# A change to a kernel

A Trainium2 kernel in raw Bass. Each change is traced through the code before it is run; then its result is given, and at the end why.

## The inputs

From the reference program:

~~~python
D_MODEL = 1024
BATCH = 1
SEQ = 256
DEPTH = 2
CTX_LEN = 256
GRID_W = 64
HEAD_DIM = 64
ROPE_THETA = 10000.0
EPS = 1e-6
NEG_INF = -1e30
D_FF = 2816
N_BRANCH = 4
BRANCH_W = 256
WA_Q_HEADS = 4
WA_KV_HEADS = 2
WA_WINDOW = 128
WA_BLOCK = 128
NA_HEADS = 4
NA_ROWS = 8
NA_COLS = 16
NA_QCOLS = 16
NA_KCOLS = 32
GA_Q_HEADS = 4
GA_KV_HEADS = 2
GA_BLOCK = 128
SSM_HEADS = 4
SSM_HEAD_DIM = 64
SSM_GROUPS = 2
SSM_STATE = 128
SSM_CONV = 5
SSM_CHUNK = 128
SSM_INNER = SSM_HEADS * SSM_HEAD_DIM
SSM_CONV_CH = SSM_INNER + 2 * SSM_GROUPS * SSM_STATE
IN_SIZES = (WA_Q_HEADS * HEAD_DIM, WA_KV_HEADS * HEAD_DIM, WA_KV_HEADS * HEAD_DIM,
            NA_HEADS * HEAD_DIM, NA_HEADS * HEAD_DIM, NA_HEADS * HEAD_DIM,
            GA_Q_HEADS * HEAD_DIM, GA_KV_HEADS * HEAD_DIM, GA_KV_HEADS * HEAD_DIM,
            SSM_INNER, SSM_CONV_CH, 2 * SSM_HEADS,
            N_BRANCH * D_MODEL)
kernel_name = 'hybrid_flow_backbone'
~~~

The reference program's inputs, by name, type and shape:

~~~text
x: float32 [1, 256, 1024]
c: float32 [1, 1024]
ctx: float32 [1, 256, 1024]
c_ctx: float32 [1024]
w_mod: float32 [2, 1024, 9216]
b_mod: float32 [2, 9216]
norm_ffn1: float32 [2, 1024]
ffn1_w_gate: float32 [2, 1024, 2816]
ffn1_w_up: float32 [2, 1024, 2816]
ffn1_w_down: float32 [2, 2816, 1024]
norm_mix: float32 [2, 1024]
w_in: float32 [2, 1024, 6920]
b_gate: float32 [2, 4096]
attn_sink: float32 [2, 4]
na_rpb: float32 [2, 4, 15, 31]
qk_norm_q: float32 [2, 64]
qk_norm_k: float32 [2, 64]
ssm_conv_w: float32 [2, 5, 768]
ssm_conv_b: float32 [2, 768]
ssm_dt_bias: float32 [2, 2, 4]
ssm_a_log: float32 [2, 2, 4]
ssm_d: float32 [2, 4]
ssm_norm: float32 [2, 256]
w_branch: float32 [2, 4, 256, 1024]
w_out: float32 [2, 1024, 1024]
norm_ffn2: float32 [2, 1024]
ffn2_w_gate: float32 [2, 1024, 2816]
ffn2_w_up: float32 [2, 1024, 2816]
ffn2_w_down: float32 [2, 2816, 1024]
final_norm: float32 [1024]
~~~

## The kernel

This version passes the check below. Parts that the changes do not touch are left out, as marked.

~~~python
from contextlib import ExitStack
import numpy as np
import concourse.bass as bass
from concourse import mybir
F32 = mybir.dt.float32
F32R = mybir.dt.float32r
ALU = mybir.AluOpType
ACT = mybir.ActivationFunctionType
AX_X = mybir.AxisListType.X
P = 128
LAYERS = 2
D = 1024
DC = D // P
LAT, CTX = 256, 256
TOK = LAT + CTX
FF = 2816
HD = 64
# ... lines 18 to 20 left out
SCALE = HD ** -0.5
# ... lines 22 to 26 left out
MOD_CHUNKS = 9 * DC
AQ, AK, AV, BQ, BK, BV, CQ, CK, CV, Z, XS, SB_, SC_ = 0, 2, 3, 4, 6, 8, 10, 12, 13, 14, 16, 18, 20
# ... lines 29 to 42 left out
V_BMOD, V_NORM, V_BGATE = 0, 72, 96
V_CONVW, V_CONVB, V_SNORM, V_QG, V_KG, V_FIN = 0, 30, 36, 38, 39, 40
PACK2 = 48
CONST_COLS = {}
# ... lines 47 to 57 left out
        lo, hi = CONST_COLS[name]
# ... lines 59 to 93 left out
class Signal:
# ... lines 95 to 97 left out
    def done(self, ins, step=None):
        ins.then_inc(self.sem, self.by)
        self.count += self.by
        self.values[self.name, step] = self.count
    def mark(self, step):
        self.values[self.name, step] = self.count
    def wait(self, eng, step):
        eng.wait_ge(self.sem, self.values.get((self.name, step), self.by))
class Unit:
    def __init__(self, kind, rows, dmas):
# ... lines 108 to 121 stand in the diff
    units, first = [], {}
    def stage(name, n, kind, rows, dmas=1):
        first[name] = len(units)
        units.extend(Unit(kind, rows, dmas) for _ in range(n))
    for l in range(LAYERS):
        if l == 0:
            stage("mod", MOD_FIRST, "mod", DC)
        for ffn in (1, 2):
            if ffn == 2:
                stage(("in", l), IN_CHUNKS, "product", DC)
                stage(("gates", l), EARLY, "product", DC)
                for d in range(DC):
# ... lines 134 to 147 stand in the diff
        count[unit.slot] += 16 * unit.dmas
        unit.loaded = count[unit.slot]
        unit.product = products
        products += unit.kind == "product"
    return units, first
def build(nc, values, x, c, ctx_tokens, c_ctx, w_mod, b_mod, norm_ffn1, ffn1_w_gate, ffn1_w_up, ffn1_w_down,
# ... lines 154 to 156 left out
    units, first = plan_units()
    product_units = [u for u, unit in enumerate(units) if unit.kind == "product"]
    ffn_weights = {1: (ffn1_w_gate, ffn1_w_up, ffn1_w_down), 2: (ffn2_w_gate, ffn2_w_up, ffn2_w_down)}
    with ExitStack() as ctx:
        def sb(name, shape, dt=F32, where=ctx):
            return where.enter_context(nc.sbuf_tensor(name, shape, dt))
        def signal(name, by=1):
            return Signal(nc, ctx, name, values, by)
        X = sb("X", [P, DC, TOK])
        h_hi = sb("h_hi", [P, DC, TOK], F32R)
        h_lo = sb("h_lo", [P, DC, TOK], F32R)
        raw = [sb(f"raw{s}", [P, SLOT_ROWS, P]) for s in range(SLOTS)]
        w_hi = [sb(f"w_hi{s}", [P, SLOT_ROWS, P], F32R) for s in range(2)]
        w_lo = [sb(f"w_lo{s}", [P, SLOT_ROWS, P], F32R) for s in range(2)]
# ... lines 171 to 177 left out
        mod = sb("mod", [P, MOD_CHUNKS, 2])
        gain = sb("gain", [P, 3, DC, 2])
        rstd = sb("rstd", [P, TOK])
        wa = sb("wa", [P, 2, TOK])
        wb = sb("wb", [P, 2, TOK])
# ... lines 183 to 191 left out
        gatev = sb("gatev", [P, 3, DC, 2])
# ... lines 193 to 206 left out
            inner_hi = sb("inner_hi", [P, 8, TOK], F32R, region)
            inner_lo = sb("inner_lo", [P, 8, TOK], F32R, region)
        with ExitStack() as region:
            Q = sb("Q", [P, 8, TOK], F32, region)
# ... lines 211 to 228 left out
        bank = [ctx.enter_context(nc.psum_tensor(f"bank{b}", [P, TOK], F32)) for b in range(8)]
        def const(name):
            lo, hi = CONST_COLS[name]
            return cst[:, lo:hi]
# ... lines 233 to 235 left out
        unit_done = ctx.enter_context(nc.semaphore("unit_done"))
        hi_made = ctx.enter_context(nc.semaphore("hi_made"))
        lo_made = ctx.enter_context(nc.semaphore("lo_made"))
        hi_used = ctx.enter_context(nc.semaphore("hi_used"))
# ... lines 240 to 243 left out
        added = ctx.enter_context(nc.semaphore("added"))
# ... lines 245 to 257 left out
        start_copied = signal("start_copied")
        cond_ready = signal("cond_ready")
# ... lines 260 to 265 stand in the diff
        h_hi_made = signal("h_hi_made")
        h_made = signal("h_made")
# ... lines 268 to 356 left out
        def streams(n):
            return range(n // LAT)
        inner_first = {}
        n_inner = 0
        for l in range(LAYERS):
            for ffn in (1, 2):
                for part, (_, n) in enumerate(PARTS):
                    inner_first[l, ffn, part] = n_inner
                    n_inner += n
        add_first = {}
        n_add = 0
# ... lines 368 to 378 stand in the diff
            if name == "out":
                return (l, 2), tokens(l, "ffn2")
            if name == (2, 2):
# ... lines 382 to 387 stand in the diff
            if name == (1, 2) and d == TURN_AT:
                return [(l, "rest")]
            return [(l + 1, "in")] if name == (2, 2) and d == TURN_AT and l + 1 < LAYERS else []
        @block.sync
        def _(sp):
            def columns(w, l, col, rows=None, row0=0):
                v = w[l].rearrange("(c p) n -> p c n", p=P)
                if rows is not None:
                    v = v[:, row0:row0 + rows, :]
                return v[:, :, bass.ds(col, P)]
            def load(u, i, per, *sources):
                unit = units[u]
                if u >= SLOTS or not isinstance(i, int):
                    old = units[u - SLOTS + per[0]]
                    if old.kind == "mod":
                        sp.wait_ge(unit_done, u - SLOTS + 1 + i * per[0])
                    else:
                        sp.wait_ge(lo_made, old.product - per[1] + 1 + i * per[1])
                for rows, src in sources:
                    sp.dma_start(raw[unit.slot][:, rows[0]:rows[1], :], src).then_inc(loaded[unit.slot], 16)
            def stage(u0, n, source):
                for j in range(SLOTS):
                    load(u0 + j, 0, (0, 0), *source(j))
                turns = (n - SLOTS) // SLOTS
                if turns > 0:
                    with sp.Fori(1, turns + 1) as i:
                        for j in range(SLOTS):
                            load(u0 + j, i, (SLOTS, SLOTS), *source(i * SLOTS + j))
                for j in range(SLOTS * (turns + 1), n):
                    load(u0 + j, 0, (0, 0), *source(j))
            cond_loads.done(sp.dma_start(cond_in[0:DC, :], c.rearrange("a (r c) -> (a r) c", c=P)))
            cond_loads.done(sp.dma_start(cond_in[DC:2 * DC, :], c_ctx.rearrange("(r c) -> r c", c=P)), "all")
            for l in range(LAYERS):
                if l == 0:
                    stage(first["mod"], MOD_FIRST, lambda j: [((0, DC), columns(w_mod, 0, j * P))])
                for ffn in (1, 2):
                    wg, wu, wd = ffn_weights[ffn]
                    if ffn == 2:
# ... lines 426 to 431 left out
                        for d in range(DC):
                            if d + AHEAD < DC:
# ... lines 434 to 440 stand in the diff
                        ahead = extra[2] if extra else 0
                        step = 1 + ahead
                        def turn_loads(i, per):
                            for j in range(4):
                                for q in range(ahead):
                                    load(u0 + step * j + q, i, per, ((0, DC), columns(
                                        w_mod, extra[0], i * (4 * ahead * P) + (extra[1] + ahead * j + q) * P)))
                                load(u0 + step * j + step - 1, i, per,
                                     ((0, DC), columns((wg, wu)[j % 2], l, i * (2 * P) + (c0 + j // 2) * P)))
# ... lines 450 to 456 stand in the diff
            out_stored.wait(sp, 1)
        def split_hi(act, n, i=0, per=(0, 0)):
# ... lines 459 to 462 left out
            if n >= 2:
                act.wait_ge(hi_used, n - 1 + i * per[1])
                act.wait_ge(lo_made, n - 1 + i * per[1])
            act.activation(w_hi[n % 2][:, 0:unit.rows, :], raw[unit.slot][:, 0:unit.rows, :], ACT.Copy).then_inc(hi_made, 1)
        def split_lo(dve, n, i=0, per=(0, 0)):
# ... lines 468 to 471 left out
            if n >= 2:
                dve.wait_ge(unit_done, product_units[n - 2] + 1 + i * per[0])
            dve.tensor_tensor(w_lo[n % 2][:, 0:unit.rows, :], raw[unit.slot][:, 0:unit.rows, :],
                              w_hi[n % 2][:, 0:unit.rows, :].bitcast(F32), ALU.subtract).then_inc(lo_made, 1)
# ... lines 476 to 482 left out
        def at(u0, j, i, step=1):
# ... lines 484 to 489 left out
        for key in sorted(MOD_AT):
# ... lines 491 to 496 left out
        def _(pe):
            def product(u, i, per, *terms):
                unit = units[u]
                s = unit.product % 2
                pe.wait_ge(hi_made, unit.product + 1 + i * per[1])
                for psum, row0, rows, rhs, before in terms:
                    for k in range(rows):
                        if before:
                            before(k)
                        hi, lo = rhs(k)
                        pe.matmul(psum, w_hi[s][:, row0 + k, :], hi, start=(k == 0), stop=False)
                        mm = pe.matmul(psum, w_hi[s][:, row0 + k, :], lo, start=False, stop=False)
                mm.then_inc(hi_used, 1)
                pe.wait_ge(lo_made, unit.product + 1 + i * per[1])
                for psum, row0, rows, rhs, _ in terms:
                    for k in range(rows):
                        mm = pe.matmul(psum, w_lo[s][:, row0 + k, :], rhs(k)[0], start=False, stop=(k == rows - 1))
                mm.then_inc(unit_done, 1)
# ... lines 515 to 529 left out
            def branch_product(l, d, n):
# ... lines 531 to 534 left out
                pe.wait_ge(lo_made, unit.product + 1)
                if d > 0 and d != 6:
                    merged.wait(pe, (l, d - 1 if d < 7 else 5))
                for k in range(4):
                    psum = branch_bank(d, k)[:, 0:n]
# ... lines 540 to 545 left out
                    if k == 3:
                        mm.then_inc(hi_used, 1)
# ... lines 548 to 550 left out
                        branch_done.done(mm, (l, d, k))
                mm.then_inc(unit_done, 1)
# ... lines 553 to 583 stand in the diff
                if j == 0 and m is not None:
                    pe.wait_ge(mod_copied, m)
                for k in range(DC):
                    rows = slice(32 * (k % 4), 32 * (k % 4) + 32)
                    mm = pe.matmul(bank[7][rows, j * P:(j + 1) * P], cact[:, k, :], raw[unit.slot][:, k, :],
                                   start=(k < 4), stop=(k >= 4))
                mm.then_inc(unit_done, 1)
            def turn_modulation(l, portion):
                mod_loads.wait(pe, (l, portion))
                r0, r1, _, _ = PORTIONS[l, portion]
# ... lines 594 to 600 left out
            def up(l, ffn, part, n):
# ... lines 602 to 607 left out
                def body(i):
                    start = 0
                    if part == 0 and isinstance(i, int) and i == 0:
# ... lines 611 to 613 left out
                        for j in range(2):
                            pe.wait_ge(silu_done if j == 0 else inner_made, c0)
# ... lines 616 to 618 left out
                    for j in range(start, 4):
# ... lines 620 to 623 left out
                        if not (isinstance(i, int) and i == 0):
                            read = silu_done if j % 2 == 0 else inner_made
                            pe.wait_ge(read, i * 2 + (c0 + j // 2 - 1))
                        product(*at(u0, j, i, step), (bank[j][:, 0:n], 0, DC, h_rhs(n), None))
                turns(pe, PARTS[part][1] // 2, body)
            def between(l, name, d):
# ... lines 630 to 645 stand in the diff
                if step == "qk":
                    n = in_tokens(l, NORMED[i])
                    if i > 0:
                        act_read.wait(pe, (l, "qk", i - 1))
                    squares.wait(pe, (l, "qk", i))
# ... lines 651 to 724 left out
            for l in range(LAYERS):
                last_layer = l == LAYERS - 1
                if l == 0:
                    cond_ready.wait(pe, "c")
                    cleared.wait(pe, "all")
                    for i in range(MOD_FIRST // 4):
# ... lines 731 to 734 left out
                        for k in start_chunks(i):
                            if k == 0:
                                pack_loads.wait(pe, "all")
                            if k >= 3:
                                start_copied.wait(pe, ("x", k - 3))
# ... lines 740 to 746 stand in the diff
                    down(l, 1, part, TOK)
                u0 = first["in", l]
                for pos, c in enumerate(IN_ORDER):
                    if pos >= 4:
                        projected.wait(pe, (l, IN_ORDER[pos - 4]))
                    if pos == 0:
                        const_loads.wait(pe, "all")
                        pe.wait_ge(inner_made, inner_first[l, 1, 2] + PARTS[2][1])
# ... lines 755 to 819 left out
                for t in range(mixer_turns(last_layer)):
# ... lines 821 to 824 left out
                    for j, idx in enumerate(gates_at(last_layer, t)):
# ... lines 826 to 828 left out
                        if j == 0:
# ... lines 830 to 837 left out
                            if t == last_source + 4:
                                for g in range(2):
                                    squares.wait(pe, (l, "ssm", g))
# ... lines 841 to 843 left out
                for d in range(DC):
# ... lines 845 to 848 left out
                        lo_pass(first["gate", l, j], bank[6][:, 0:n], n)
                    if d == 6:
# ... lines 851 to 861 stand in the diff
                for part in range(len(PARTS)):
                    up(l, 2, part, n)
                    down(l, 2, part, n)
            for t in range(2):
                for half in range(2):
                    for k in range(4 * half, 4 * half + 4):
                        if t == 0:
                            normed.wait(pe, ("final", k))
                        mm = pe.transpose(bank[2 * t + half][:, (k % 4) * P:(k % 4 + 1) * P], X[:, k, t * P:(t + 1) * P], const("ident"))
# ... lines 871 to 893 stand in the diff
                step = step_of(l, ffn, part)
                def body(i):
                    straight = isinstance(i, int)
                    for j in range(4):
                        _, ii, per = at(u0, j, i, step)
# ... lines 899 to 903 left out
                        if j % 2 == 0:
                            act.wait_ge(unit_done, u0 + step * (j + 1) + i * (4 * step))
                            if not (straight and c + 2 * i < 2):
                                act.wait_ge(inner_made, i * 2 + (c - 1))
                            act.activation(wa[:, (j // 2) % 2, 0:n], bank[j][:, 0:n], ACT.Silu).then_inc(silu_done, 1)
# ... lines 909 to 913 left out
            def copy_modulation(done, m):
                act.wait_ge(unit_done, done)
                if not (isinstance(m, int) and m == 0):
                    act.wait_ge(mod_stored, m * 32)
# ... lines 918 to 930 stand in the diff
                    n = in_tokens(l, c)
                    projected.wait(act, (l, c))
# ... lines 933 to 982 left out
            for l in range(LAYERS):
                last_layer = l == LAYERS - 1
                if l == 0:
                    for i in range(MOD_FIRST // 4):
# ... lines 987 to 995 left out
                                                             ACT.Copy), "packs")
                        for k in start_chunks(i):
# ... lines 998 to 1012 stand in the diff
                for pos, c in enumerate(IN_ORDER):
                    n = in_tokens(l, c)
                    split_hi(act, units[u0 + pos].product + 2)
                    act.wait_ge(unit_done, u0 + pos + 1)
                    src = bank[pos % 4][:, 0:n]
                    if XS <= c < XS + 6:
# ... lines 1019 to 1023 left out
                        ins = act.activation(padded[i % 2][:, 0:n // LAT, 2:2 + LAT], src.rearrange("p (s t) -> p s t", t=LAT), ACT.Copy)
                    else:
                        ins = act.activation(chunk(c)[:, 0:n], src, ACT.Silu if c in (Z, Z + 1) else ACT.Copy)
# ... lines 1027 to 1128 left out
                def split_merged(k):
                    merged.wait(act, (l, k))
                    if k == 0:
                        act.wait_ge(unit_done, first["gate", l, DC - 1] + 1)
                    h_hi_made.done(act.activation(h_hi[:, k, 0:n], Q[:, k, 0:n], ACT.Copy), (l, "merged", k))
                for d in range(DC):
# ... lines 1135 to 1138 left out
                    split_hi(act, units[first["branch", l, d]].product + 2)
                for k in range(DC):
# ... lines 1141 to 1151 stand in the diff
                    ins = act.activation(out_rows[:, t, half * 512:(half + 1) * 512], bank[2 * t + half][:, :], ACT.Copy)
                    start_copied.done(ins, ("out", t))
        @block.vector
        def _(dve):
            def link(ins):
                dve_link(dve, ins)
# ... lines 1158 to 1197 stand in the diff
                step = step_of(l, ffn, part)
                def body(i):
                    straight = isinstance(i, int)
                    for j in range(4):
                        _, ii, per = at(u0, j, i, step)
# ... lines 1203 to 1205 left out
                        if j % 2 == 1:
                            dve.wait_ge(unit_done, u0 + step * (j + 1) + i * (4 * step))
# ... lines 1208 to 1210 left out
                            dve.tensor_tensor(wb[:, b, 0:n], bank[j][:, 0:n], wa[:, b, 0:n], ALU.mult).then_inc(inner_made, 1)
                        if j % 2 == 1:
                            dve.wait_ge(inner_hi_made, i * 2 + (c + 1))
                            at_chunk = bass.ds(i * 2 + j // 2, 1)
                            dve.tensor_tensor(inner_lo[:, at_chunk, 0:n], wb[:, b:b + 1, 0:n],
# ... lines 1216 to 1239 stand in the diff
                                           vec1[:, l, V_BMOD + r0:V_BMOD + r1], ALU.add))
                for i in norms:
# ... lines 1242 to 1247 left out
                vectors.wait(dve, (l, portion))
            def prepare(l, step, i):
# ... lines 1250 to 1302 left out
                elif step == "cumtok":
                    link(dve.tensor_scalar(nct[:, :, :], bank[4][:, 0:32].rearrange("p (t r) -> p t r", t=4), -1.0, None, ALU.mult))
                    for j in range(2):
                        ins = dve.tensor_tensor(tct[:, j, :], tot[:, :], nct[:, 2 + j, :], ALU.add)
                    prepared.done(ins, (l, "cumtok", 0))
            start_loads.wait(dve, "all")
            for l in range(LAYERS):
                for g in range(2):
                    for half in range(2):
                        rows = slice(half * HD, (half + 1) * HD)
                        head = 4 * l + 2 * g + half
                        ins = dve.tensor_copy(skip_w[rows, l, g:g + 1], skip_all[rows, head:head + 1])
            link(ins)
            for l in range(LAYERS):
                last_layer = l == LAYERS - 1
# ... lines 1318 to 1333 stand in the diff
                for i in range(2):
                    ins = dve.memset(padded[i][:, :, 0:2], 0.0)
                    ins = dve.memset(padded[i][:, :, 2 + LAT:4 + LAT], 0.0)
# ... lines 1337 to 1440 left out
                for d in range(DC):
# ... lines 1442 to 1445 left out
                    for k in range(4):
# ... lines 1447 to 1449 left out
                        else:
                            dve.wait_ge(unit_done, first["branch", l, d] + 1)
# ... lines 1452 to 1454 left out
                    for k in range(1, 4):
                        merging.wait(dve, (l, d, k))
                        ins = dve.tensor_tensor(Q[:, d, 0:nq], Q[:, d, 0:nq], (gate_slot(d, k) if k < 3 else last_gate(d))[:, 0:nq], ALU.add)
                        if k < 3:
                            link(ins)
                    merged.done(ins, (l, d))
                    split_lo(dve, units[first["branch", l, d]].product + 2)
                for k in range(DC):
# ... lines 1463 to 1474 stand in the diff
        @block.gpsimd
        def _(pool):
# ... lines 1477 to 1484 left out
            def load_modulation(l, portion):
                pool.wait_ge(mod_stored, 32 * portion_fours[l, portion])
                r0, r1, _, _ = PORTIONS[l, portion]
                if portion != "in":
                    mod_turned.wait(pool, (l, "gate" if (l, portion) == (0, "rest") else "in"))
# ... lines 1490 to 1520 left out
            def mixer_transfers(l):
# ... lines 1522 to 1540 left out
                for d in range(DC):
# ... lines 1542 to 1544 left out
                        turned.wait(pool, (l, len(tasks) - 1, 1))
                    else:
# ... lines 1547 to 1552 stand in the diff
            load_modulation(0, "in")
            for l in range(LAYERS):
# ... lines 1555 to 1558 left out
            for key in sorted(MOD_AT):
                l, chunk0, ahead = MOD_AT[key]
                if key == (0, 1, 1):
# ... lines 1562 to 1578 stand in the diff
        'ffn2_w_up', 'ffn2_w_down', 'final_norm']
_OUTS = [((1, LAT, D), 'float32')]
# ... lines 1581 to 1588 left out
    for _ in range(2):
# ... lines 1590 to 1596 left out
~~~

## The check

Each version is built for the chip and then run in the instruction-level simulator with its race detector on. The run must end, and the outputs must be finite and agree with the reference within bounds. A version can fail by a data race, a semaphore race, a deadlock, NaN or inf, wrong values, a read of memory that it has not written, or a refusal by the build. The simulator fills memory that was never written with NaN and refuses most reads of bytes that still belong to an earlier tile.

## Change 1, to the kernel above

~~~diff
--- before.py
+++ after.py
@@ -108,14 +108,19 @@
         self.kind, self.rows, self.dmas = kind, rows, dmas
 SLOTS = 4
 SLOT_ROWS = 8
-PARTS = [(0, 8), (8, 8), (16, 6)]
+PARTS = [(0, 8), (8, 6), (14, 8)]
 MOD_FIRST = 16
 AHEAD = 3
 STORED = 3 * DC
 EARLY = STORED + AHEAD
-MOD_AT = {(0, 1, 0): (0, 16, 1), (0, 1, 1): (0, 32, 1), (0, 1, 2): (0, 48, 2),
-          (0, 2, 0): (1, 0, 1), (0, 2, 1): (1, 16, 1), (0, 2, 2): (1, 32, 1),
-          (1, 1, 0): (1, 44, 1), (1, 1, 2): (1, 60, 1)}
+MOD_AT = {(0, 1, 0): (0, 16, 1), (0, 1, 1): (0, 32, 2), (0, 1, 2): (0, 56, 1),
+          (0, 2, 0): (1, 0, 1), (0, 2, 1): (1, 16, 1), (0, 2, 2): (1, 28, 1),
+          (1, 1, 0): (1, 44, 1), (1, 1, 1): (1, 60, 1)}
+HALVED = [(0, (1, 2)), (0, "out"), (0, (2, 2)), (1, (1, 2))]
+def sweep_halves(l, name):
+    return 2 if (l, name) in HALVED else 1
+def sweep_steps(l, name):
+    return DC * sweep_halves(l, name)
 PORTIONS = {(0, "in"): (0, 2 * DC, (0,), ()), (0, "gate"): (2 * DC, 3 * DC, (), (0,)), (0, "rest"): (3 * DC, 9 * DC, (1, 2), (1, 2)),
             (1, "in"): (0, 3 * DC, (0,), (0,)), (1, "rest"): (3 * DC, 9 * DC, (1, 2), (1, 2))}
 def plan_units():
@@ -134,14 +139,14 @@
                     if d + AHEAD < DC:
                         stage(("gate", l, d + AHEAD), 1, "product", DC)
                     stage(("branch", l, d), 1, "product", DC)
-                stage(("out", l), DC, "product", DC)
+                stage(("out", l), sweep_steps(l, "out"), "product", DC)
             for part, (_, n) in enumerate(PARTS):
                 first["up", l, ffn, part] = len(units)
                 for _ in range(2 * n):
                     if (l, ffn, part) in MOD_AT:
                         units.extend(Unit("mod", DC, 1) for _ in range(MOD_AT[l, ffn, part][2]))
                     units.append(Unit("product", DC, 1))
-                stage(("down", l, ffn, part), DC, "product", n)
+                stage(("down", l, ffn, part), sweep_steps(l, (ffn, part)), "product", n)
     count, products = [0] * SLOTS, 0
     for u, unit in enumerate(units):
         unit.slot = u % SLOTS
@@ -260,6 +265,7 @@
         vectors = signal("vectors")
         squares = signal("squares")
         summed = signal("summed")
+        pooled = signal("pooled")
         sums = signal("sums")
         roots = signal("roots")
         normed = signal("normed")
@@ -368,11 +374,11 @@
         for l in range(LAYERS):
             for step in [(1, 0), (1, 1), (1, 2), "out", (2, 0), (2, 1), (2, 2)]:
                 add_first[l, step] = n_add
-                n_add += DC
+                n_add += sweep_steps(l, step)
         COND_AT = 256 + 2 * PACK2
         def start_chunks(i):
             return range(2 * i, 2 * i + 2)
-        TURN_AT = 5
+        TURN_AT = 6
         def next_norm(l, name):
             if name == (1, 2):
                 return (l, "mix"), TOK
@@ -382,6 +388,10 @@
                 return ((l + 1, 1), TOK) if l + 1 < LAYERS else (("final", 0), LAT)
             return None, 0
         n_roots = {next_norm(l, name)[0]: 3 * l + i for l in range(LAYERS) for i, name in enumerate([(1, 2), "out", (2, 2)])}
+        def norm_vectors(key):
+            return {1: 0, "mix": 1, 2: 2}[key[1]]
+        def stream_cols(st):
+            return slice(st * LAT, (st + 1) * LAT)
         def next_modulation(l, name, d):
             if (l, name, d) == (0, (1, 0), 0):
                 return [(0, "gate")]
@@ -434,7 +444,8 @@
                                 gate_load(first["gate", l, d + AHEAD], 3, d + AHEAD)
                             load(first["branch", l, d], 0, (0, 0),
                                  ((0, DC), w_branch[l].rearrange("k (c p) n -> p (k c) n", p=P)[:, :, d * P:(d + 1) * P]))
-                        stage(first["out", l], DC, lambda j: [((0, DC), columns(w_out, l, j * P))])
+                        for again in range(sweep_halves(l, "out")):
+                            stage(first["out", l] + again * DC, DC, lambda j: [((0, DC), columns(w_out, l, j * P))])
                     for part, (c0, n) in enumerate(PARTS):
                         u0 = first["up", l, ffn, part]
                         extra = MOD_AT.get((l, ffn, part))
@@ -450,7 +461,8 @@
                         turn_loads(0, (0, 0))
                         with sp.Fori(1, n // 2) as i:
                             turn_loads(i, (4 * step, 4))
-                        stage(first["down", l, ffn, part], DC, lambda j: [((0, n), columns(wd, l, j * P, n, c0))])
+                        for again in range(sweep_halves(l, (ffn, part))):
+                            stage(first["down", l, ffn, part] + again * DC, DC, lambda j: [((0, n), columns(wd, l, j * P, n, c0))])
             for t in range(2):
                 start_copied.wait(sp, ("out", t))
                 out_stored.done(sp.dma_start(out[0, t * P:(t + 1) * P, :], out_rows[:, t, :]), t)
@@ -553,31 +565,37 @@
             def first_pair(a, b, n, key, between=None):
                 for u, i, per in (a, b):
                     pe.wait_ge(lo_made, units[u].product + 1 + i * per[1])
-                for step in range(DC + 2):
-                    for which, ((u, _, _), k) in enumerate(((a, step), (b, step - 2))):
-                        if not 0 <= k < DC:
-                            continue
-                        if which == 0:
-                            h_made.wait(pe, (*key, k))
-                        s = units[u].product % 2
-                        psum, hi, lo = bank[which][:, 0:n], h_hi[:, k, 0:n], h_lo[:, k, 0:n]
-                        pe.matmul(psum, w_hi[s][:, k, :], hi, start=(k == 0), stop=False)
-                        mm = pe.matmul(psum, w_hi[s][:, k, :], lo, start=False, stop=False)
-                        if k == DC - 1:
-                            mm.then_inc(hi_used, 1)
-                        mm = pe.matmul(psum, w_lo[s][:, k, :], hi, start=False, stop=(k == DC - 1))
-                        if k == DC - 1:
-                            mm.then_inc(unit_done, 1)
-                            if which == 0 and between:
-                                between()
+                for st in streams(n):
+                    cols = stream_cols(st)
+                    last = st == streams(n)[-1]
+                    for step in range(DC + 2):
+                        if (st, step) == (0, 4) and key != (0, 1) and n > LAT:
+                            sum_squares(key, 1)
+                        for which, ((u, _, _), k) in enumerate(((a, step), (b, step - 2))):
+                            if not 0 <= k < DC:
+                                continue
+                            if which == 0:
+                                h_made.wait(pe, (*key, k, st))
+                            s = units[u].product % 2
+                            psum, hi, lo = bank[which][:, cols], h_hi[:, k, cols], h_lo[:, k, cols]
+                            pe.matmul(psum, w_hi[s][:, k, :], hi, start=(k == 0), stop=False)
+                            mm = pe.matmul(psum, w_hi[s][:, k, :], lo, start=False, stop=False)
+                            if k == DC - 1 and last:
+                                mm.then_inc(hi_used, 1)
+                            mm = pe.matmul(psum, w_lo[s][:, k, :], hi, start=False, stop=(k == DC - 1))
+                            if k == DC - 1 and last:
+                                mm.then_inc(unit_done, 1)
+                                if which == 0 and between:
+                                    between()
             def h_rhs(n):
                 return lambda k: (h_hi[:, k, 0:n], h_lo[:, k, 0:n])
-            def sum_squares(key, n):
-                summed.wait(pe, (key, DC - 2))
-                pe.matmul(bank[6][:, 0:n], const("ones"), wb[:, 1, 0:n], start=True, stop=False)
-                squares.wait(pe, (key, DC - 1))
-                mm = pe.matmul(bank[6][:, 0:n], const("ones"), wa[:, (DC - 1) % 2, 0:n], start=False, stop=True)
-                sums.done(mm, key)
+            def sum_squares(key, st):
+                cols = stream_cols(st)
+                (summed if key == (0, 1) else pooled).wait(pe, (key, DC - 2, st))
+                pe.matmul(bank[6][:, cols], const("ones"), wb[:, 1, cols], start=True, stop=False)
+                squares.wait(pe, (key, DC - 1, st))
+                mm = pe.matmul(bank[6][:, cols], const("ones"), wa[:, (DC - 1) % 2, cols], start=False, stop=True)
+                sums.done(mm, (key, st))
             def modulation(u, i, per, j, m):
                 unit = units[u]
                 pe.wait_ge(loaded[unit.slot], unit.loaded + i * (16 * per[0] // SLOTS))
@@ -630,16 +648,19 @@
                 key, n = next_norm(l, name)
                 for args in next_modulation(l, name, d):
                     turn_modulation(*args)
-                if key and d == DC - 1:
-                    sum_squares(key, n)
+                if key and (l, name) in HALVED and d == DC:
+                    sum_squares(key, 0)
+                if key and (l, name) not in HALVED and d == DC - 1:
+                    sum_squares(key, 0)
             def down(l, ffn, part, n):
                 u0, a0 = first["down", l, ffn, part], add_first[l, (ffn, part)]
                 rows = PARTS[part][1]
                 last = inner_first[l, ffn, part] + rows
-                for d in range(DC):
+                for d in range(sweep_steps(l, (ffn, part))):
                     if a0 + d >= 2:
                         pe.wait_ge(added, a0 + d - 1)
-                    product(u0 + d, 0, (0, 0), (bank[4 + d % 2][:, 0:n], 0, rows, lambda k: (inner_hi[:, k, 0:n], inner_lo[:, k, 0:n]),
+                    cols = stream_cols(d // DC) if (l, (ffn, part)) in HALVED else slice(0, n)
+                    product(u0 + d, 0, (0, 0), (bank[4 + d % 2][:, cols], 0, rows, lambda k: (inner_hi[:, k, cols], inner_lo[:, k, cols]),
                                                 (lambda k: pe.wait_ge(inner_lo_made, last - rows + k + 1)) if d == 0 else None))
                     between(l, (ffn, part), d)
             def prepare(l, step, i):
@@ -740,7 +761,8 @@
                             for t in range(4):
                                 mm = pe.transpose(bank[1 + k % 3][:, t * P:(t + 1) * P], x_in[:, t, k * P:(k + 1) * P], const("ident"))
                             pe_start.done(mm, ("x", k))
-                    sum_squares((0, 1), TOK)
+                    for st in range(2):
+                        sum_squares((0, 1), st)
                     turn_modulation(0, "in")
                 for part in range(len(PARTS)):
                     up(l, 1, part, TOK)
@@ -851,11 +873,12 @@
                         gate_open.wait(pe, (l, STORED + DC - 1))
                     branch_product(l, d, n)
                 u0, a0 = first["out", l], add_first[l, "out"]
-                for d in range(DC):
+                for d in range(sweep_steps(l, "out")):
                     pe.wait_ge(added, a0 + d - 1)
+                    cols = stream_cols(d // DC) if (l, "out") in HALVED else slice(0, n)
                     if d == 0:
                         merged.wait(pe, (l, 6))
-                    product(u0 + d, 0, (0, 0), (bank[4 + d % 2][:, 0:n], 0, DC, h_rhs(n),
+                    product(u0 + d, 0, (0, 0), (bank[4 + d % 2][:, cols], 0, DC, lambda k: (h_hi[:, k, cols], h_lo[:, k, cols]),
                                                 (lambda k: h_made.wait(pe, (l, "merged", k))) if d == 0 else None))
                     between(l, "out", d)
                 n = tokens(l, "ffn2")
@@ -871,23 +894,31 @@
                     pe_start.done(mm, ("out", t, half))
         @block.scalar
         def _(act):
-            def square(key, n, k):
+            def square(key, k, st):
                 if k >= 2:
-                    summed.wait(act, (key, max(k - 2, 1)))
-                squares.done(act.activation(wa[:, k % 2, 0:n], X[:, k, 0:n], ACT.Square), (key, k))
+                    pooled.wait(act, (key, max(k - 2, 1), st))
+                squares.done(act.activation(wa[:, k % 2, stream_cols(st)], X[:, k, stream_cols(st)], ACT.Square), (key, k, st))
+            def square_start(k):
+                if k >= 2:
+                    summed.wait(act, ((0, 1), max(k - 2, 1), 1))
+                squares.done(act.activation(wa[:, k % 2, :], X[:, k, :], ACT.Square), ((0, 1), k, 0))
+                squares.mark(((0, 1), k, 1))
             def root(key, psum_signal, step, psum, dst, scale):
                 psum_signal.wait(act, step)
                 roots.done(act.activation(dst, psum, ACT.Sqrt, bias=eps_col[0:psum.shape[0], 0:1], scale=scale), key)
-            def norm_block(l, which, n, mod_i):
-                root((l, which), sums, (l, which), bank[6][:, 0:n], rstd[:, 0:n], 1.0 / D)
-                vectors.wait(act, (l, "in" if mod_i == 0 else "rest"))
-                for k in range(DC):
-                    normed.wait(act, (l, which, k))
-                    for st in streams(n):
-                        cols = slice(st * LAT, (st + 1) * LAT)
-                        ins = act.activation(h_hi[:, k, cols], wa[:, k % 2, cols], ACT.Identity,
-                                             bias=mod[:, 3 * mod_i * DC + k, st:st + 1])
-                    h_hi_made.done(ins, (l, which, k))
+            def norm_root(key, st):
+                root((key, st), sums, (key, st), bank[6][:, stream_cols(st)], rstd[:, stream_cols(st)], 1.0 / D)
+                if key[0] != "final":
+                    vectors.wait(act, (key[0], "in" if key[1] == 1 else "rest"))
+            def norm_hi(key, k, st):
+                normed.wait(act, (*key, k, st))
+                h_hi_made.done(act.activation(h_hi[:, k, stream_cols(st)], wa[:, k % 2, stream_cols(st)], ACT.Identity,
+                                              bias=mod[:, 3 * norm_vectors(key) * DC + k, st:st + 1]), (*key, k, st))
+            def norm_block(key, halves):
+                for st in halves:
+                    norm_root(key, st)
+                    for k in range(DC):
+                        norm_hi(key, k, st)
             def up(l, ffn, part, n):
                 u0, c0 = first["up", l, ffn, part], inner_first[l, ffn, part]
                 n0 = units[u0].product
@@ -918,13 +949,18 @@
                 act.activation(mod_row[:, :], bank[7][:, :], ACT.Copy).then_inc(mod_copied, 1)
             def block_splits(l, name, u0):
                 key, n = next_norm(l, name)
-                for d in range(DC):
+                halved = (l, name) in HALVED
+                for d in range(sweep_steps(l, name)):
                     if key and d == 0:
                         act.activation(early_root[:, n_roots[key]:n_roots[key] + 1], eps_col[:, 0:1], ACT.Sqrt)
                     split_hi(act, units[u0].product + d + 2)
                     if key:
                         act.wait_ge(added, add_first[l, name] + d + 1)
-                        square(key, n, d)
+                        square(key, d % DC, d // DC)
+                        if halved and d == DC:
+                            norm_root(key, 0)
+                        if halved and d >= DC:
+                            norm_hi(key, d - DC, 0)
             def prepare(l, step, i):
                 if step == "square":
                     c = NORMED[i]
@@ -998,15 +1034,15 @@
                             pe_start.wait(act, ("x", k))
                             start_copied.done(act.activation(X[:, k, :], bank[1 + k % 3][:, :], ACT.Copy), ("x", k))
                             start_copied.wait(act, ("x", k))
-                            square((0, 1), TOK, k)
+                            square_start(k)
                     const_loads.done(act.dma_start(cst[:, FIRST_CONSTS:CONSTS], consts[:, FIRST_CONSTS:CONSTS]), "all")
                     for s in range(2):
                         split_hi(act, s)
-                norm_block(l, 1, TOK, 0)
+                norm_block((l, 1), range(2) if l == 0 else range(1, 2))
                 for part in range(len(PARTS)):
                     up(l, 1, part, TOK)
                     block_splits(l, (1, part), first["down", l, 1, part])
-                norm_block(l, "mix", TOK, 1)
+                norm_block((l, "mix"), range(1, 2))
                 layer_loads.wait(act, l)
                 act_prepared.done(act.activation(wdt_hi[:, :, :], wdt_raw[:, :, :], ACT.Copy), (l, "wdt_hi"))
                 u0 = first["in", l]
@@ -1141,11 +1177,11 @@
                     split_merged(k)
                 block_splits(l, "out", first["out", l])
                 n = tokens(l, "ffn2")
-                norm_block(l, 2, n, 2)
+                norm_block((l, 2), range(1) if last_layer else range(1, 2))
                 for part in range(len(PARTS)):
                     up(l, 2, part, n)
                     block_splits(l, (2, part), first["down", l, 2, part])
-            root("final", sums, ("final", 0), bank[6][:, 0:LAT], rstd[:, 0:LAT], 1.0 / D)
+            norm_root(("final", 0), 0)
             for t in range(2):
                 for half in range(2):
                     pe_start.wait(act, ("out", t, half))
@@ -1158,40 +1194,37 @@
             def split_h(key, n, source, k):
                 h_hi_made.wait(dve, (*key, k))
                 h_made.done(dve.tensor_tensor(h_lo[:, k, 0:n], source, h_hi[:, k, 0:n].bitcast(F32), ALU.subtract), (*key, k))
-            def add_square(key, n, k):
-                squares.wait(dve, (key, k))
+            def add_square_start(k):
+                squares.wait(dve, ((0, 1), k, 1))
                 if k == 1:
-                    summed.done(dve.tensor_tensor(wb[:, 1, 0:n], wa[:, 0, 0:n], wa[:, 1, 0:n], ALU.add), (key, k))
+                    summed.done(dve.tensor_tensor(wb[:, 1, :], wa[:, 0, :], wa[:, 1, :], ALU.add), ((0, 1), k, 0))
                 elif k > 1:
-                    summed.wait(dve, (key, k - 1))
-                    summed.done(dve.tensor_tensor(wb[:, 1, 0:n], wb[:, 1, 0:n], wa[:, k % 2, 0:n], ALU.add), (key, k))
-            def invert_root(key, n):
-                roots.wait(dve, key)
-                link(dve.reciprocal(rstd[:, 0:n], rstd[:, 0:n]))
-            def norm_block(l, which, n, mod_i):
-                key = (l, which)
-                if key != (0, 1):
-                    invert_root(key, n)
-                for k in range(DC + 1):
-                    if k < DC:
-                        if k >= 2:
-                            h_hi_made.wait(dve, (l, which, k - 2))
-                            h_made.wait(dve, (l, which, k - 2))
-                        for st in streams(n):
-                            cols = slice(st * LAT, (st + 1) * LAT)
-                            ins = dve.scalar_tensor_tensor(out=wa[:, k % 2, cols], in0=X[:, k, cols], scalar=gain[:, mod_i, k, st:st + 1],
-                                                           in1=rstd[:, cols], op0=ALU.mult, op1=ALU.mult)
-                        normed.done(ins, (l, which, k))
-                    if k >= 1:
-                        j = k - 1
-                        normed.wait(dve, (l, which, j))
-                        h_hi_made.wait(dve, (l, which, j))
-                        for st in streams(n):
-                            cols = slice(st * LAT, (st + 1) * LAT)
-                            ins = dve.scalar_tensor_tensor(out=h_lo[:, j, cols], in0=wa[:, j % 2, cols],
-                                                           scalar=mod[:, 3 * mod_i * DC + j, st:st + 1],
-                                                           in1=h_hi[:, j, cols].bitcast(F32), op0=ALU.add, op1=ALU.subtract)
-                        h_made.done(ins, (l, which, j))
+                    summed.wait(dve, ((0, 1), k - 1, 1))
+                    summed.done(dve.tensor_tensor(wb[:, 1, :], wb[:, 1, :], wa[:, k % 2, :], ALU.add), ((0, 1), k, 0))
+                summed.mark(((0, 1), k, 1))
+            def norm_invert(key, st):
+                roots.wait(dve, (key, st))
+                link(dve.reciprocal(rstd[:, stream_cols(st)], rstd[:, stream_cols(st)]))
+            def norm_scale(key, k, st):
+                if k >= 2:
+                    h_hi_made.wait(dve, (*key, k - 2, st))
+                    h_made.wait(dve, (*key, k - 2, st))
+                normed.done(dve.scalar_tensor_tensor(out=wa[:, k % 2, stream_cols(st)], in0=X[:, k, stream_cols(st)], scalar=gain[:, norm_vectors(key), k, st:st + 1],
+                                                     in1=rstd[:, stream_cols(st)], op0=ALU.mult, op1=ALU.mult), (*key, k, st))
+            def norm_lo(key, k, st):
+                normed.wait(dve, (*key, k, st))
+                h_hi_made.wait(dve, (*key, k, st))
+                h_made.done(dve.scalar_tensor_tensor(out=h_lo[:, k, stream_cols(st)], in0=wa[:, k % 2, stream_cols(st)],
+                                                     scalar=mod[:, 3 * norm_vectors(key) * DC + k, st:st + 1],
+                                                     in1=h_hi[:, k, stream_cols(st)].bitcast(F32), op0=ALU.add, op1=ALU.subtract), (*key, k, st))
+            def norm_block(key, halves):
+                for st in halves:
+                    norm_invert(key, st)
+                    for k in range(DC + 1):
+                        if k < DC:
+                            norm_scale(key, k, st)
+                        if k >= 1:
+                            norm_lo(key, k - 1, st)
             def up(l, ffn, part, n):
                 u0, c0 = first["up", l, ffn, part], inner_first[l, ffn, part]
                 n0 = units[u0].product
@@ -1216,24 +1249,31 @@
                                               inner_hi[:, at_chunk, 0:n].bitcast(F32), ALU.subtract).then_inc(inner_lo_made, 1)
                 turns(dve, PARTS[part][1] // 2, body)
             def add_block(l, name, u0, n, gate_i):
-                norm_key, norm_n = next_norm(l, name)
-                for d in range(DC):
+                key, _ = next_norm(l, name)
+                halved = (l, name) in HALVED
+                for d in range(sweep_steps(l, name)):
                     split_lo(dve, units[u0 + d].product + 2)
-                    if norm_key and d > 0:
-                        add_square(norm_key, norm_n, d - 1)
                     for args in next_modulation(l, name, d):
                         modulation_vectors(*args)
                     dve.wait_ge(unit_done, u0 + d + 1)
-                    for st in streams(n):
-                        cols = slice(st * LAT, (st + 1) * LAT)
-                        ins = dve.scalar_tensor_tensor(out=X[:, d, cols], in0=bank[4 + d % 2][:, cols], scalar=gatev[:, gate_i, d, st:st + 1],
-                                                       in1=X[:, d, cols], op0=ALU.mult, op1=ALU.add)
+                    for st in [d // DC] if halved else streams(n):
+                        ins = dve.scalar_tensor_tensor(out=X[:, d % DC, stream_cols(st)], in0=bank[4 + d % 2][:, stream_cols(st)],
+                                                       scalar=gatev[:, gate_i, d % DC, st:st + 1],
+                                                       in1=X[:, d % DC, stream_cols(st)], op0=ALU.mult, op1=ALU.add)
                     ins.then_inc(added, 1)
+                    if halved and d == DC:
+                        norm_invert(key, 0)
+                    if halved and d >= DC:
+                        norm_scale(key, d - DC, 0)
+                        if d > DC:
+                            norm_lo(key, d - DC - 1, 0)
+                if halved:
+                    norm_lo(key, DC - 1, 0)
             def modulation_vectors(l, portion):
                 mod_turned.wait(dve, (l, portion))
                 start_copied.wait(dve, "packs")
                 if (l, portion) == (1, "in"):
-                    dve.wait_ge(added, add_first[l - 1, (1, 2)] + DC)
+                    dve.wait_ge(added, add_first[l - 1, (1, 2)] + sweep_steps(l - 1, (1, 2)))
                 r0, r1, norms, gates = PORTIONS[l, portion]
                 for s in range(2):
                     link(dve.tensor_tensor(mod[:, r0:r1, s], bank[7][:, s * MOD_CHUNKS + r0:s * MOD_CHUNKS + r1],
@@ -1318,16 +1358,15 @@
                 nq = tokens(l, "q")
                 if l == 0:
                     for k in range(DC - 1):
-                        add_square((0, 1), TOK, k)
+                        add_square_start(k)
                     for s in range(2):
                         split_lo(dve, s)
-                    invert_root((0, 1), TOK)
                     modulation_vectors(0, "in")
-                norm_block(l, 1, TOK, 0)
+                norm_block((l, 1), range(2) if l == 0 else range(1, 2))
                 for part in range(len(PARTS)):
                     up(l, 1, part, TOK)
                     add_block(l, (1, part), first["down", l, 1, part], TOK, 0)
-                norm_block(l, "mix", TOK, 1)
+                norm_block((l, "mix"), range(1, 2))
                 act_prepared.wait(dve, (l, "wdt_hi"))
                 prepared.done(dve.tensor_tensor(wdt_lo[:, :, :], wdt_raw[:, :, :], wdt_hi[:, :, :].bitcast(F32), ALU.subtract), (l, "wdt"))
                 u0 = first["in", l]
@@ -1463,12 +1502,11 @@
                     split_h((l, "merged"), nq, Q[:, k, 0:nq], k)
                 add_block(l, "out", first["out", l], nq, 1)
                 n = tokens(l, "ffn2")
-                norm_block(l, 2, n, 2)
+                norm_block((l, 2), range(1) if last_layer else range(1, 2))
                 for part in range(len(PARTS)):
                     up(l, 2, part, n)
                     add_block(l, (2, part), first["down", l, 2, part], n, 2)
-            roots.wait(dve, "final")
-            link(dve.reciprocal(rstd[:, 0:LAT], rstd[:, 0:LAT]))
+            norm_invert(("final", 0), 0)
             for k in range(DC):
                 normed.done(dve.scalar_tensor_tensor(out=X[:, k, 0:LAT], in0=X[:, k, 0:LAT], scalar=vec2[:, 0, V_FIN + k:V_FIN + k + 1],
                                                      in1=rstd[:, 0:LAT], op0=ALU.mult, op1=ALU.mult), ("final", k))
@@ -1547,6 +1585,16 @@
                         merged.wait(pool, (l, d - 2))
                     for k in range(3):
                         gates_loaded[d % 2].done(pool.dma_start(gate_slot(d, k)[:, 0:n], gate_rows[l, k * DC + d, :, 0:n]), (l, d))
+            def add_squares(l, name):
+                key, n = next_norm(l, name)
+                for st in streams(n):
+                    squares.wait(pool, (key, 0, st))
+                    for k in range(1, DC - 1):
+                        squares.wait(pool, (key, k, st))
+                        if k > 1:
+                            pooled.wait(pool, (key, k - 1, st))
+                        before = wa[:, 0, stream_cols(st)] if k == 1 else wb[:, 1, stream_cols(st)]
+                        pooled.done(pool.tensor_tensor(wb[:, 1, stream_cols(st)], before, wa[:, k % 2, stream_cols(st)], ALU.add), (key, k, st))
             small_loads(0)
             with pool.Fori(0, MOD_FIRST // 4) as i:
                 store_modulation(0, i * 4, i)
@@ -1562,17 +1610,23 @@
                     load_modulation(0, "gate")
                 if key == (0, 2, 0):
                     load_modulation(0, "rest")
+                    add_squares(0, (1, 2))
                     neighbourhood_bias(0)
                     mixer_transfers(0)
+                    add_squares(0, "out")
                 if key == (1, 1, 0):
                     load_modulation(1, "in")
+                    add_squares(0, (2, 2))
                     small_loads(1)
                 m0 = mod_first[key]
                 with pool.Fori(0, PARTS[key[2]][1] // 2 * ahead) as i:
                     store_modulation(l, i * 4 + chunk0, i + m0)
             load_modulation(1, "rest")
+            add_squares(1, (1, 2))
             neighbourhood_bias(1)
             mixer_transfers(1)
+            add_squares(1, "out")
+            add_squares(1, (2, 2))
 _INS = ['x', 'c', 'ctx', 'c_ctx', 'w_mod', 'b_mod', 'norm_ffn1', 'ffn1_w_gate', 'ffn1_w_up', 'ffn1_w_down',
         'norm_mix', 'w_in', 'b_gate', 'attn_sink', 'na_rpb', 'qk_norm_q', 'qk_norm_k', 'ssm_conv_w', 'ssm_conv_b',
         'ssm_dt_bias', 'ssm_a_log', 'ssm_d', 'ssm_norm', 'w_branch', 'w_out', 'norm_ffn2', 'ffn2_w_gate',
~~~

### Trace

1. Hunks in order.
- PARTS become 8, 6, 8. MOD_AT is re-laid, and HALVED, `sweep_halves` and `sweep_steps` are added. Out and down sweeps have 8 or 16 units.
- `pooled` is added, `n_add` is adapted, TURN_AT goes from 5 to 6, and SP repeats stages.
- PE: `first_pair` runs per stream. `sum_squares` takes one stream in bank 6. Down and out write half columns of banks 4/5.
- ACT: squares, roots and h_hi are per stream, partly inside `block_splits`.
- DVE: `norm_*` helpers are added, and the stream 0 norm moves inside `add_block`. `square_start` and `add_square_start` serve key (0,1).
- Pool: `add_squares` accumulates wa into wb[:,1].

2. Modulation coverage. Layer 0 has the start 0..16, then 16+2·8·1=32, 32+2·6·2=56, and 56+16=72. Layer 1 has 0..16, 16+12=28, 28+16=44, 44+16=60, and 60+12=72. Every chunk is covered once. Portion (1,"in") needs rows 0..24, which are stored by part (0,2,1), before `load_modulation(1,"in")`. Closed.

3. Slots. Up parts have 2n(1+ahead) units: 32, 36, 32, or 12 where nothing is ahead and n=6. All are multiples of 4, so the loop strides keep each slot. Doubled sweeps add 8, so product parity holds. The second `stage` call reloads through `units[u-SLOTS]` and waits `lo_made`. Chunks 8..13 use local inner rows 0..5, and `down` takes rows=6.

4. Is the modulation ready for the earlier norm? `next_modulation` returns "rest" at d=6 of (1,2), and next layer's "in" at d=6 of (2,2). DVE runs `modulation_vectors` at d=6 and ends with `vectors.wait`. The first `norm_scale` is at d=8. ACT waits `vectors` in `norm_root`. PE turns it after product 6, which needs nothing from DVE later than its split and add at d=4. No cycle.

5. Halved sweep, first trips. At d=0, PE writes bank 4 cols 0:256 and DVE adds to X[:,0,0:256]. ACT waits `added` a0+1 and squares into wa[:,0,0:256]. At d=2, `square` waits `pooled (key,1,0)`, whose Pool add has read both wa slots. Pool waits its own previous sum before k=2, which also covers the Q7 warning about consecutive Pool instructions. At d=7 the last square is made, and Pool stops at k=6 as PE expects.

6. At d=8, PE writes bank 4 cols 256:512 after `added` a0+7, so d=6 has been read. Then `sum_squares(key,0)` waits `pooled (key,6,0)` and `squares (key,7,0)`. ACT's square of (0, st 1) touches wa cols 256:512 only. `norm_root` waits `sums (key,0)`, and DVE inverts after `roots`. `norm_scale` then overwrites wa[:,0,0:256], last read by Pool k=6, and `sums` covers that.

7. Deadlock in the overlap? At d=9 DVE needs hi_made of product n0+11. ACT reaches it after `norm_hi(0)`, which needs only normed 0, done by DVE at d=8. PE d=10 uses splits issued at d=8. `norm_scale(2)` at d=10 waits h_hi_made and h_made of k=0, both done by d=9. At d=15 DVE scales 7, does lo 6, and after the loop lo 7; ACT has made hi 7. It closes.

8. Does the early norm destroy operands of "out"? For d≥8 the product reads `h_hi[:, k, cols]` with cols 256:512. `norm_hi` and `norm_lo` write 0:256, after sums that follow product 8 on PE. All stream 0 reads are finished. In the down sweeps only inner_hi and inner_lo are read.

9. Same-engine DVE reads. X[:,k,0:256] was written at d=k, and the chain added → squares → sums → roots orders it. For stream 1 the `roots (key,1)` wait does the same. The reciprocal is linked, and wa in `norm_lo` is behind `normed.wait`.

10. `first_pair`: in stream 0, bank 0 ends at step 7 and bank 1 at step 9, before stream 1 starts either. The Trainium skill's PSUM page says a start clears written bits of the whole bank; no open group shares it. At step 4 PE has waited h_made for k=0..3, which follows ACT's root on bank 6 cols 0:256. `sum_squares(key,1)` is therefore ordered after that read. ACT's `norm_root(key,1)` waits for exactly these sums, and DVE then supplies stream 1. No cycle.

11. Key (0,1) differs. PE runs `for st in range(2): sum_squares((0, 1), st)` back to back; the marks make stream 1's waits equal stream 0's. ACT waits `sums` 1 and reads bank 6 cols 0:256. Are PE's matmuls to cols 256:512 of bank 6 ordered against it? No printed semaphore does so. Bytes are disjoint, but the Trainium skill's PSUM page counts another address in the same bank and quadrant as a collision when simultaneous.

12. Timing of step 11. After its last square, ACT issues a DMA and two `split_hi` copies of 1024 elements each, about 1.04 µs each by the skill's ScalarE formula, so the root starts at least 2 µs later. The stream 0 and stream 1 sums are four 256-column matmuls started near the end of the same square. The skill gives no fp32 matmul rate; even at several passes each they should be finished or nearly so. Overlap is possible, not certain. Started groups are complete, so values are unharmed.

13. Key names. `norm_vectors` maps 1, "mix", 2 to 0, 1, 2, and is never called for "final". `norm_root(("final",0),0)` skips vectors. For (1,"out") and (1,(2,2)) n=LAT, `halved` is false, sums come at d=7, and `n > LAT` skips the second sum. `(1,2)` uses `range(1)` on both engines. The pair (1,1) starts stream 1 only, since stream 0 came from (0,(2,2)). The call sites of `first_pair` are left out.

14. Pool order. At (0,2,0) it loads "rest", adds (0,(1,2)), then does bias, transfers and "out". At (1,1,0) it loads "in" before adding (2,2), so d=6 is not starved. The last calls follow the program. fp32 SBUF operands are legal on GpSimd. wb[:,1] is next written by DVE after unit_done, following PE's read.

15. Weighing. Values, waits and slots close. The riskiest access is ACT's read of bank 6 in the first norm beside PE's other-half matmuls. The bytes are disjoint and the two `split_hi` copies separate them in time, but no semaphore does. The forecast is a pass, with a bank conflict as the main alternative.

Verdict before the run: it passes the check (chance of passing: 62 in 100).

### Result

The version failed with a data race.

~~~text
PsumBankConflict: PSUM bank conflict (core 0): Activation READ(bank6) and the earlier PE WRITE(bank6) both use PSUM bank 6, partitions 0-31, and nothing orders them: the earlier instruction is PE instruction #169 and engine Activation is only synchronized with PE instructions through #167.
Prior Instruction I-1876 :  PE Matmult wait:S[squares]>=8 out=[dt.float32@bank6_set+256:[[512, 128], [1, 256]]] in=[dt.float32@wa_set+768:[[1024, 128], [1, 256]], dt.float32@cst_set+128:[[3712, 128], [1, 128]]] start_tensor_calc=False stop_tensor_calc=True tile_size=(128, 128) tile_position=(0, 0)  update:S[sums]++1
Current Instruction I-15644 : ACT Activation wait:S[sums]>=1 out=[dt.float32@rstd_set:[[512, 128], [1, 256]]] in=[dt.float32@bank6_set:[[512, 128], [1, 256]], dt.float32@eps_col_set:[[1, 128], [1, 1]], 0.0009765625, 0] func=ActivationFunctionType.Sqrt  update:S[roots]++1
~~~

## Trying a fix

Step 11 found this: PE #169 closes stream 1's sum in bank 6, while Activation's Sqrt for stream 0 waits only `sums` >= 1, hence #167. That root must wait for both sums. Later norms are ordered by step 10, so only key `(0, 1)` needs it.

~~~diff
--- before.py
+++ after.py
@@ -908,5 +908,5 @@
                 roots.done(act.activation(dst, psum, ACT.Sqrt, bias=eps_col[0:psum.shape[0], 0:1], scale=scale), key)
             def norm_root(key, st):
-                root((key, st), sums, (key, st), bank[6][:, stream_cols(st)], rstd[:, stream_cols(st)], 1.0 / D)
+                root((key, st), sums, (key, 1 if key == (0, 1) else st), bank[6][:, stream_cols(st)], rstd[:, stream_cols(st)], 1.0 / D)
                 if key[0] != "final":
                     vectors.wait(act, (key[0], "in" if key[1] == 1 else "rest"))
~~~

Both roots of the first norm now wait for `sums` >= 2, so PE's last write to bank 6 precedes either read. PE issues the two sums back to back and needs nothing from the root for them, so no cycle arises. No count changes. The remaining risk is a second fault behind the first, in the halved sweeps or in left-out callers; the printed waits there close, so a pass is expected. Chance of passing: 82 in 100.

The patched version passed the check.

The run confirms that this bank conflict is gone and that no second fault showed in the check; the patched version was not run on a chip. The patch cures the fault. It gives up the overlap of the first norm's stream 0 root with stream 1's sum; the halved sweeps stay. A PE wait on that root between the two passes would be another place to mend it; that was not run.

## Why change 1 failed

The message supplies the deciding rule: an access by one engine that nothing orders after another engine's write to the same PSUM bank and quadrant is a conflict. The Trainium skill's PSUM page agrees, and says disjoint columns do not help.

Before the change, one whole-width group made one increment, so the root followed every write.

On a chip, a real overlap would raise `PSUM_COLLISION` and could return wrong sums. The two `split_hi` copies ahead of the root on ACT's in-order queue probably keep them apart. Not run.

The trace in hindsight. Step 12 went wrong. Step 11 had the pair exactly and wrote "No printed semaphore does so". Step 12 then estimated that the matmuls "should be finished or nearly so", and step 15 carried that into a pass. It assumed that probable timing could stand in for an order. Step 12's last sentence, that "values are unharmed" because the groups are complete, is also false for the overlap it allows: the Trainium skill's PSUM page says colliding reads return wrong data even at disjoint columns.

The order could be followed on paper: after `sums>=1` nothing on ACT waits for the second pass before the read. Guarding by bank and quadrant with semaphores needed no timing estimate, and step 12 itself admitted that it had no matmul rate.

Step 10 is sound for the other keys with two streams, where `h_made.wait` for k=0 to 3 stands between the root and `sum_squares(key, 1)`.

Step 3's list of up sizes is incomplete: 24 units occur for n=6 with one ahead, and 16 for n=8 with none. Both are multiples of 4, so its conclusion stands. The patched version passed with only the wait of step 11's pair changed.

To carry over. When two engines use the same PSUM bank and quadrant, as when one accumulation is split into column halves with a completion count each, check that waits, direct or through a chain, order their accesses even where the columns are disjoint, and do not let a timing estimate close an unordered pair.
